# A change to a kernel

A Trainium2 kernel in Tile for eight cores. Each change is traced through the code before it is run; then its result is given, and at the end why.

## The inputs

From the reference program:

~~~python
D_MODEL = 1024
BATCH = 1
SEQ = 256
DEPTH = 2
GRID_W = 64
CTX_LEN = 256
N_MIXERS = 2
N_ATT_LAYERS = (DEPTH + 1) // 2
N_MLSTM_LAYERS = DEPTH // 2
ATT_HEADS = 8
ATT_KV_HEADS = 2
ATT_GROUP = ATT_HEADS // ATT_KV_HEADS
ATT_HEAD_DIM = D_MODEL // ATT_HEADS
ROPE_PAIRS_PER_AXIS = ATT_HEAD_DIM // 4
ROPE_THETA = 10000.0
Q_BLOCK = 128
MLSTM_HEADS = 4
MLSTM_V_DIM = D_MODEL // MLSTM_HEADS
MLSTM_QK_DIM = MLSTM_V_DIM // 2
MLSTM_CONV_W = 3
MLSTM_CHUNK = 64
D_FF = 2816
N_MOD = 9
DEEPNORM_ALPHA = (2.0 * DEPTH) ** 0.25
DEEPNORM_BETA = (8.0 * DEPTH) ** -0.25
LN_EPS = 1e-5
RMS_EPS = 1e-6
kernel_name = "hybrid_gqa_mlstm_macaron_dit"
_drawn_inputs = setup_float32
def setup_float32(seed: int = 0) -> dict:
    key = jax.random.key(0)
    ks = jax.random.split(key, 24)
    D = D_MODEL
    HQK = MLSTM_HEADS * MLSTM_QK_DIM
    HV = MLSTM_HEADS * MLSTM_V_DIM
    att_cols = (ATT_HEADS + 2 * ATT_KV_HEADS) * ATT_HEAD_DIM
    ml_cols = 2 * HQK + HV + D + 4 * MLSTM_HEADS
    def nrm(k, shape, scale):
        return jax.random.normal(k, shape, jnp.float32) * scale
    forget_b = jnp.linspace(3.0, 6.0, MLSTM_HEADS, dtype=jnp.float32)
    gnoise = nrm(ks[15], (N_MLSTM_LAYERS, 4, MLSTM_HEADS), 0.1)
    gate_b = gnoise + jnp.stack([jnp.zeros_like(forget_b), forget_b, jnp.zeros_like(forget_b), forget_b], axis=0)[None]
    return {
        "x": nrm(ks[0], (BATCH, SEQ, D), 1.0),
        "c": nrm(ks[1], (BATCH, D), 1.0),
        "ctx": nrm(ks[2], (BATCH, CTX_LEN, D), 1.0),
        "c_ctx": nrm(ks[3], (D,), 1.0),
        "ada_w": nrm(ks[4], (DEPTH, D, N_MOD * D), 0.5 * D ** -0.5),
        "ada_b": nrm(ks[5], (DEPTH, N_MOD * D), 0.02),
        "ln_g": 1.0 + nrm(ks[6], (DEPTH, 3, D), 0.02),
        "ln_b": nrm(ks[7], (DEPTH, 3, D), 0.02),
        "ffn_w_in": nrm(ks[8], (DEPTH, 2, D, 2 * D_FF), D ** -0.5),
        "ffn_w_out": nrm(ks[9], (DEPTH, 2, D_FF, D), DEEPNORM_BETA * D_FF ** -0.5),
        "att_w_in": nrm(ks[10], (N_ATT_LAYERS, D, att_cols), D ** -0.5),
        "att_q_gain": 1.0 + nrm(ks[11], (N_ATT_LAYERS, ATT_HEAD_DIM), 0.02),
        "att_k_gain": 1.0 + nrm(ks[12], (N_ATT_LAYERS, ATT_HEAD_DIM), 0.02),
        "att_w_out": nrm(ks[13], (N_ATT_LAYERS, D, D), DEEPNORM_BETA * D ** -0.5),
        "ml_w_in": nrm(ks[14], (N_MLSTM_LAYERS, D, ml_cols), D ** -0.5),
        "ml_gate_b": gate_b.reshape(N_MLSTM_LAYERS, 4 * MLSTM_HEADS),
        "ml_conv_w": nrm(ks[16], (N_MLSTM_LAYERS, MLSTM_CONV_W, 2 * HQK), MLSTM_CONV_W ** -0.5),
        "ml_conv_b": nrm(ks[17], (N_MLSTM_LAYERS, 2 * HQK), 0.02),
        "ml_norm_g": 1.0 + nrm(ks[18], (N_MLSTM_LAYERS, D), 0.02),
        "ml_w_out": nrm(ks[19], (N_MLSTM_LAYERS, D, D), DEEPNORM_BETA * D ** -0.5),
    }
def setup_float32(seed=0):
    import zlib
    import numpy as np
    out = dict(_drawn_inputs(seed))
    spreads = {}
    factors = {'ctx': 3.983,
     'ada_b': 6.562,
     'att_q_gain': 23.268,
     'att_k_gain': 28.307,
     'ml_conv_b': 8.0,
     'ml_norm_g': 47.761}
    for name, (base, spread) in spreads.items():
        noise = np.random.default_rng([zlib.crc32(name.encode()), seed]).standard_normal(out[name].shape)
        drawn = base * np.exp(spread * noise) if base else spread * noise
        out[name] = __import__('jax').numpy.asarray(drawn.astype(out[name].dtype))
    for name, factor in factors.items():
        out[name] = (out[name] * factor).astype(out[name].dtype)
    return out
def setup_inputs():
    return {k: jnp.asarray(v).astype(jnp.bfloat16) for k, v in setup_float32(0).items()}
~~~

## The kernel

This version passes the check below. Parts that the changes do not touch are left out, as marked.

~~~python
import numpy as np
from concourse import bass, mybir
BF = mybir.dt.bfloat16
F32 = mybir.dt.float32
I32 = mybir.dt.int32
A = mybir.AluOpType
AF = mybir.ActivationFunctionType
AX = mybir.AxisListType.X
RG = [list(range(8))]
D = 1024
DFF = 2816
FS = 352
ALPHA = 4.0 ** 0.25
LN_EPS = 1e-5
RMS_EPS = 1e-6
BIG = 1e30
RSQRT_MAGIC = float(0x5F3759DF)
def input_shard_spec():
    return {}
def _tables():
    p = np.arange(128)
    s, t = p[:, None], p[None, :]
# ... lines 23 to 41 left out
class _Clock:
    def __init__(self):
        self.t = 0.0
        self.flags = {}
    def flag(self, name, delay):
        self.flags[name] = self.t + delay
    def run(self, gens):
        state = []
        for g in gens:
            state.append([g, None, 0.0, 0.0, 1, 0.0])
        live = [s for s in state if self._step(s, self.t)]
        while live:
            ready = []
            for s in live:
                if s[1] is not None:
                    if s[1] not in self.flags:
                        continue
                    s[2] = max(s[2], self.flags[s[1]])
                    s[3] = s[2]
                    s[1] = None
                    self._resume(s)
                    if s[1] is not None:
                        continue
                ready.append(s)
            ready = [s for s in ready if s[0] is not None]
            live = [s for s in live if s[0] is not None]
            if not ready:
                if not live:
                    break
                continue
            now = [s for s in ready if s[2] <= self.t]
            if now:
                s = min(now, key=lambda s: (s[4], s[3]))
            else:
                s = min(ready, key=lambda s: (s[2], s[4]))
            self.t = max(self.t, s[2]) + s[5]
            if not self._step(s, self.t):
                live.remove(s)
    def _resume(self, s):
        self._step(s, s[2])
    def _step(self, s, t):
# ... lines 83 to 87 left out
        if isinstance(y, str):
            s[1] = y
            s[2] = t
            return True
        urgency, cost, delay = y
        s[2] = t + delay
        if delay > 0 or s[4] != urgency:
            s[3] = s[2]
        s[4], s[5] = urgency, cost
        return True
def kernel(tc, ins, outs):
    nc = tc.nc
    V, S, T, G = nc.vector, nc.scalar, nc.tensor, nc.gpsimd
    consts_np, head_np = _tables()
    consts_d = nc.inline_tensor(consts_np, name="consts_tab")
    head_d = nc.inline_tensor(head_np, name="head_tab")
    pid = nc.sync.partition_id()
    pair = pid // 2
    quad = pid // 4
    other = pair * 4 + 1 - pid
    clk = _Clock()
    w = tc.sbuf_pool(name="w", bufs=1)
    act = tc.sbuf_pool(name="act", bufs=1)
    mid = tc.sbuf_pool(name="mid", bufs=2)
    ps = tc.psum_pool(name="ps", bufs=1)
    with w as w, act as act, mid as mid, ps as ps:
        def bank(tag, bufs, dt=F32, n=512):
            return ps.tile([128, n], dt, tag=tag, bufs=bufs, name=tag)
        loads = []
        def ld(out, in_, gap=3):
            i = nc.sync.dma_start(out=out, in_=in_)
            loads.append(i)
            if gap and len(loads) > gap:
                tc.add_manual_dep(i.ins, loads[-1 - gap].ins.name,
                                  mybir.DependencyInfo(mybir.DependencyClass.Sync, mybir.DependencyReason.DATA),
                                  reason="bounded outstanding loads")
            return i
        rowsA = w.tile([19, 128], BF, name="rowsA")
        ld(rowsA[0:8], ins["c"][0].rearrange("(k q) -> k q", q=128), 0)
        ld(rowsA[8:16], ins["c_ctx"][:].rearrange("(k q) -> k q", q=128), 0)
        adaw0 = w.tile([128, 8, 384], BF, name="adaw0")
        adaw1 = w.tile([128, 8, 768], BF, tag="ada", name="adaw1")
        adaw2 = w.tile([128, 8, 1152], BF, tag="ada", name="adaw2")
        ld(adaw0[:], ins["ada_w"][0][:, bass.ds(pid * 384, 384)].rearrange("(k p) c -> p k c", p=128), 0)
        ld(rowsA[16:19], ins["ada_b"][0][bass.ds(pid * 384, 384)].rearrange("(j q) -> j q", q=128), 0)
        xin = w.tile([128, 4, D], BF, tag="early", name="xin")
        ld(xin[:, 0:2], ins["ctx"][0].rearrange("(b p) d -> p b d", p=128), 0)
        win = [[None] * 2 for _ in range(2)]
        wout = [[None] * 2 for _ in range(2)]
        def load_win(layer, n):
            wi = w.tile([128, 8, 2, FS], BF, tag="win", bufs=3, name=f"win{layer}{n}")
            win[layer][n] = wi
            for h in range(2):
                ld(wi[:, :, h, :],
                   ins["ffn_w_in"][layer, n][:, bass.ds(pid * FS + h * DFF, FS)].rearrange("(k p) c -> p k c", p=128))
        def load_wout(layer, n):
            wo = w.tile([128, 3, D], BF, tag="wout", bufs=3, name=f"wout{layer}{n}")
            wout[layer][n] = wo
            src = ins["ffn_w_out"][layer, n]
            ld(wo[:, 0:2], src[bass.ds(pid * FS, 256), :].rearrange("(c p) d -> p c d", p=128))
            ld(wo[0:96, 2], src[bass.ds(pid * FS + 256, 96), :])
        load_win(0, 0)
        ld(xin[:, 2:4], ins["x"][0].rearrange("(b p) d -> p b d", p=128))
        load_wout(0, 0)
        xown = w.tile([32, 2, D], BF, name="xown")
        ld(xown[:, 0], ins["ctx"][0][bass.ds(pid * 32, 32), :])
        ld(xown[:, 1], ins["x"][0][bass.ds(pid * 32, 32), :])
        rowsB = w.tile([96, 128], BF, name="rowsB")
        ld(rowsB[0:48], ins["ln_g"][:].rearrange("l n (k q) -> (l n k) q", q=128))
        ld(rowsB[48:96], ins["ln_b"][:].rearrange("l n (k q) -> (l n k) q", q=128))
        rowsC = w.tile([24, 128], BF, name="rowsC")
        ld(rowsC[0:6], ins["ada_b"][0][bass.ds(pid * 768 + 3072, 768)].rearrange("(j q) -> j q", q=128))
        ld(rowsC[6:15], ins["ada_b"][1][bass.ds(pid * 1152, 1152)].rearrange("(j q) -> j q", q=128))
        for h in range(2):
            ld(adaw1[:, 4 * h:4 * h + 4],
               ins["ada_w"][0][512 * h:512 * h + 512, bass.ds(pid * 768 + 3072, 768)].rearrange("(k p) c -> p k c", p=128))
        watt = w.tile([128, 8, 384], BF, name="watt")
        aw = ins["att_w_in"][0]
        for i, off in enumerate([pid * 128, quad * 128 + 1024, quad * 128 + 1280]):
            ld(watt[:, :, i * 128:(i + 1) * 128], aw[:, bass.ds(off, 128)].rearrange("(k p) c -> p k c", p=128))
        gains = w.tile([128, 2, 128], BF, name="gains")
        ld(gains[:, 0], ins["att_q_gain"][0].partition_broadcast(128))
        ld(gains[:, 1], ins["att_k_gain"][0].partition_broadcast(128))
        cst = w.tile([128, 10, 128], F32, name="cst")
        ld(cst[:], consts_d[:].rearrange("p (a b) -> p a b", a=10))
        watto = w.tile([128, D], BF, name="watto")
        ld(watto[:], ins["att_w_out"][0][bass.ds(pid * 128, 128), :])
        load_win(0, 1)
        load_wout(0, 1)
        for h in range(4):
            ld(adaw2[:, 2 * h:2 * h + 2],
               ins["ada_w"][1][256 * h:256 * h + 256, bass.ds(pid * 1152, 1152)].rearrange("(k p) c -> p k c", p=128))
        for j in range(3):
            ld(rowsC[15 + 2 * j:17 + 2 * j],
               ins["ml_conv_w"][0][j].rearrange("(h q) -> h q", h=2)[:, bass.ds(pair * 128, 128)])
        ld(rowsC[21:23], ins["ml_conv_b"][0].rearrange("(h q) -> h q", h=2)[:, bass.ds(pair * 128, 128)])
        ld(rowsC[23:24], ins["ml_norm_g"][0:1, bass.ds(pid * 128, 128)])
        load_win(1, 0)
        load_wout(1, 0)
        mw = ins["ml_w_in"][0]
        wv = w.tile([128, 8, 272], BF, name="wv")
        ld(wv[:, :, 0:128], mw[:, bass.ds(pid * 128 + 1024, 128)].rearrange("(k p) c -> p k c", p=128))
        ld(wv[:, :, 128:256], mw[:, bass.ds(other * 128 + 1024, 128)].rearrange("(k p) c -> p k c", p=128))
        ld(wv[:, :, 256:272], mw[:, 3072:3088].rearrange("(k p) c -> p k c", p=128))
        wqko = w.tile([128, 8, 3, 128], BF, name="wqko")
        for i, off in enumerate([pair * 128, pair * 128 + 512, pid * 128 + 2048]):
            ld(wqko[:, :, i], mw[:, bass.ds(off, 128)].rearrange("(k p) c -> p k c", p=128))
        gateb = w.tile([128, 16], BF, name="gateb")
        ld(gateb[:], ins["ml_gate_b"][0].partition_broadcast(128))
        headm = w.tile([128, 16], F32, name="headm")
        ld(headm[:], head_d[bass.ds(pid, 1), :].rearrange("a b -> (a b)").partition_broadcast(128))
        wmlo = w.tile([128, D], BF, name="wmlo")
        ld(wmlo[:], ins["ml_w_out"][0][bass.ds(pid * 128, 128), :])
        load_win(1, 1)
        load_wout(1, 1)
        ident = w.tile([128, 128], BF, name="ident")
        G.memset(ident[:], 1.0)
        G.affine_select(out=ident[:], in_=ident[:], compare_op=A.is_equal, fill=0.0, base=0,
                        pattern=[[-1, 128]], channel_multiplier=1)
        onesm = w.tile([128, 128], BF, name="onesm")
        V.memset(onesm[:], 1.0 / D)
        zeros = w.tile([128, 512], F32, name="zeros")
        V.memset(zeros[:], 0.0)
        onesf = w.tile([128, 128], F32, name="onesf")
        V.memset(onesf[:], 1.0)
        def rsqrt(v, shape, tag, iters, fill=()):
            fill = list(fill)
            y = mid.tile(shape, F32, tag=tag + "y", name=tag + "y")
            t = mid.tile(shape, F32, tag=tag + "t", name=tag + "t")
            V.tensor_scalar(y[:].bitcast(I32), v.bitcast(I32), -0.5, RSQRT_MAGIC - float(1 << 22), A.mult, A.add)
            for _ in range(iters):
                V.tensor_tensor(t[:], y[:], y[:], A.mult)
                if fill:
                    fill.pop(0)()
                V.tensor_tensor(t[:], t[:], v, A.mult)
                if fill:
                    fill.pop(0)()
                V.scalar_tensor_tensor(y[:], t[:], 1.5, y[:], A.subtract, A.mult)
            for f in fill:
                f()
            return y
        def exchange(dst, src, stream, **pat):
            with tc.collective(replica_groups=RG, shared_outs=[dst], sems=1, stream=stream) as cc:
                (recv,) = cc.sems
                inc = cc.remote_dma_broadcast_einops(dst, src, remote_sem=recv, **pat)
                cc.wait_inc(recv, inc, acquire=[dst])
        cs = w.tile([128, 8, 2], BF, name="cs")
        vecA = w.tile([128, 19], F32, name="vecA")
        vecC = w.tile([128, 24], F32, name="vecC")
        def cond():
            pt = bank("tp", 1, BF, 1024)
            T.transpose(pt[:, 0:19], rowsA[:], ident[0:19, 0:19])
            V.tensor_copy(vecA[:], pt[:, 0:19])
            sil = w.tile([128, 16], F32, name="sil")
            S.activation(sil[:], vecA[:, 0:16], AF.Tanh, scale=0.5)
            V.scalar_tensor_tensor(sil[:], sil[:], 1.0, vecA[:, 0:16], A.add, A.mult)
            V.tensor_scalar(cs[:, :, 1], sil[:, 0:8], 0.5, None, A.mult)
            V.tensor_scalar(cs[:, :, 0], sil[:, 8:16], 0.5, None, A.mult)
        parts = []
        def ada_part(n, wt, vec, lo, name):
            pm = bank("sm", 2)
            pmv = pm[:, 0:2 * n].rearrange("p (m s) -> p m s", s=2)
            for j in range(n):
                if j % 3 == 0:
                    yield 2, 0.8, 0
                for k in range(8):
                    T.matmul(pmv[:, j], lhsT=wt[:, k, j * 128:(j + 1) * 128], rhs=cs[:, k], start=(k == 0), stop=(k == 7))
            snd = w.tile([128, n, 2], F32, name="mods" + name)
            V.tensor_tensor(snd[:], pmv, vec.unsqueeze(2).to_broadcast([128, n, 2]), A.add)
            rcv = w.tile([128, n, 8, 2], F32, name="modr" + name)
            exchange(rcv[:].rearrange("p m d s -> p (m d s)").rearrange("p (r f) -> p r f", r=8),
                     snd[:].rearrange("p m s -> p (m s)"), "m", repeat="R p f -> S p R f")
            parts.append((lo, lo + n, rcv))
        def mod(layer, m, s):
            j = layer * 9 + m
            for lo, hi, t in parts:
                if lo <= j < hi:
                    return t[:, j - lo, :, s]
            raise KeyError(j)
        def gate_vec(layer, m, coef, s):
            g = w.tile([128, 8], F32, name=f"gate{layer}{m}{s}")
            V.tensor_scalar(g[:], mod(layer, m, s), coef, None, A.mult)
            return g
        hs = [w.tile([128, 2, 8, 32], BF, name=f"hs{s}") for s in range(2)]
        sc0 = w.tile([128, 8, 2], F32, name="sc0")
        xm = [None, None]
        def residual(s, ha):
            G.tensor_copy(hs[s][:, 0], ha)
            G.tensor_tensor(hs[s][:, 1], ha, hs[s][:, 0], A.subtract)
        def turn(s):
            pts = []
            for half in range(2):
                pt = bank("tp", 1, BF, 1024) if (s, half) == (1, 1) else bank("mm", 3, BF, 1024)
                for d4 in range(4):
                    d = half * 4 + d4
                    for b in range(2):
                        T.transpose(pt[:, d4 * 256 + b * 128:d4 * 256 + b * 128 + 128],
                                    xin[:, 2 * s + b, d * 128:(d + 1) * 128], ident[:])
                pts.append(pt)
            return pts
        def initial(s, pts):
            modA = parts[0][2]
            x = act.tile([128, 8, 8, 32], BF, tag=f"xm{s}", name=f"xm{s}")
            for half in range(2):
                for d4 in range(4):
                    d = half * 4 + d4
                    o = x[:, :, d, :]
                    i = pts[half][:, d4 * 256:(d4 + 1) * 256].rearrange("p (r t) -> p r t", r=8)
                    if d % 2 == 0:
                        S.activation(o, i, AF.Identity, scale=sc0[:, d, s:s + 1], bias=modA[:, 0, d, s:s + 1])
                    else:
                        V.tensor_scalar(o, i, sc0[:, d, s:s + 1], modA[:, 0, d, s:s + 1], A.mult, A.add)
            xm[s] = x
        def own(s):
            pt = bank("tp", 1, BF, 1024)
            for d in range(8):
                T.transpose(pt[:, d * 32:(d + 1) * 32], xown[:, s, d * 128:(d + 1) * 128], ident[0:32, 0:32])
            ha = mid.tile([128, 8, 32], F32, tag="ha", name="ha")
            V.tensor_scalar(ha[:], pt[:, 0:256].rearrange("p (d t) -> p d t", d=8), ALPHA, None, A.mult)
            residual(s, ha[:])
        lnv = w.tile([128, 96], F32, name="lnv")
        lna = w.tile([128, 96], F32, name="lna")
        def vectors():
            pt = bank("tp", 1, BF, 1024)
            T.transpose(pt[:, 0:96], rowsB[:], ident[0:96, 0:96])
            V.tensor_copy(lnv[:], pt[:, 0:96])
            V.tensor_scalar(lna[:], lnv[:], ALPHA, None, A.mult)
        def vectors_c(lo, hi):
            pt = bank("tp", 1, BF, 1024)
            T.transpose(pt[:, 0:hi], rowsC[0:hi], ident[0:hi, 0:hi])
            V.tensor_copy(vecC[:, lo:hi], pt[:, lo:hi])
        def ln_g(l, n, t):
            return t[:, (l * 3 + n) * 8:(l * 3 + n) * 8 + 8]
        def ln_b(l, n, t):
            return t[:, 48 + (l * 3 + n) * 8:48 + (l * 3 + n) * 8 + 8]
        def prep_next(s, l, n, l2, m2):
            g1 = w.tile([128, 8], F32, name=f"g1_{l}{n}{s}")
            b1 = w.tile([128, 8], F32, name=f"b1_{l}{n}{s}")
            V.scalar_tensor_tensor(g1[:], mod(l2, m2 + 1, s), 1.0, ln_g(l, n, lnv), A.add, A.mult)
            V.scalar_tensor_tensor(b1[:], mod(l2, m2 + 1, s), 1.0, ln_b(l, n, lnv), A.add, A.mult)
            V.tensor_tensor(b1[:], b1[:], mod(l2, m2, s), A.add)
            return g1[:], b1[:]
        def project_out(s, lhs, rhs, gate):
            snd = act.tile([128, 8, 8, 32], BF, tag=f"snd{s}", name=f"snd{s}")
            n = len(lhs)
            py = {}
            def mm(d, ks):
                if d % 2 == 0 and 0 in ks:
                    py[d // 2] = bank("y", 2)
                for k in ks:
                    T.matmul(py[d // 2][:, (d % 2) * 256:(d % 2 + 1) * 256], lhsT=lhs[k][:, d * 128:(d + 1) * 128],
                             rhs=rhs[k], start=(k == 0), stop=(k == n - 1))
            def out(dp):
                for i in range(2):
                    d = dp * 2 + i
                    src = py[dp][:, i * 256:(i + 1) * 256].rearrange("p (r t) -> p r t", r=8)
                    if i == 0:
                        S.activation(snd[:, :, d, :], src, AF.Copy, scale=gate[:, d:d + 1])
                    else:
                        V.tensor_scalar(snd[:, :, d, :], src, gate[:, d:d + 1], None, A.mult)
            every = list(range(n))
            yield 1, 0.12 * (2 * n - 2), 0
            mm(0, every[:-1])
            mm(2, every[:-1])
            yield 1, 0.12 * (2 * n + 2), 0
            mm(0, every[-1:])
            mm(1, every)
            out(0)
            mm(2, every[-1:])
            mm(3, every)
            out(1)
            for dp in range(2, 4):
                yield 1, 0.12 * 2 * n, 0
                mm(2 * dp, every)
                mm(2 * dp + 1, every)
                out(dp)
            rcv = act.tile([128, 8, 256], BF, tag=f"rcv{s}", name=f"rcv{s}")
            exchange(rcv[:], snd[:].rearrange("p s d t -> p s (d t)"), s, rearrange="R p S f -> S p R f")
            rc[s] = rcv
        rc = [None, None]
        def bt(ap):
            return ap.unsqueeze(1).to_broadcast([128, 8, 32])
        def bd(ap):
            return ap.unsqueeze(2).to_broadcast([128, 8, 32])
        def norm(s, l, n, g1, b1, last=False, keep=True):
            rcv = rc[s]
            yield 0, 1.1, 3.1
            pz = bank("sm", 2)
            for i in range(2):
                T.matmul(pz[:, 0:256], lhsT=ident[:], rhs=hs[s][:, i], start=(i == 0), stop=False)
            for r in range(8):
                T.matmul(pz[:, 0:256], lhsT=ident[:], rhs=rcv[:, r], start=False, stop=(r == 7))
            z = mid.tile([128, 2, 8, 32], BF, tag="z", name="z")
            pzv = pz[:, 0:256].rearrange("p (d t) -> p d t", d=8)
            with tc.high_priority():
                S.activation(z[:, 1], pzv, AF.Square, scale=0.5 ** 0.5)
                V.tensor_copy(z[:, 0], pzv)
            yield 0, 0.3, 0.6
            pst = pz[:, 256:320]
            for d in range(8):
                T.matmul(pst, lhsT=onesm[:], rhs=z[:, :, d, :], start=(d == 0), stop=(d == 7))
            mean, e2 = pst[:, 0:32], pst[:, 32:64]
            with tc.high_priority():
                v = mid.tile([128, 32], F32, tag="v", name="v")
                mc = mid.tile([128, 32], F32, tag="mc", name="mc")
                zc = mid.tile([128, 8, 32], F32, tag="zc", name="zc")
                zg = mid.tile([128, 8, 32], F32, tag="zg", name="zg")
                V.tensor_copy(mc[:], mean)
                V.scalar_tensor_tensor(v[:], mc[:], 0.5, mc[:], A.mult, A.mult)
                V.tensor_tensor(v[:], e2, v[:], A.subtract)
                V.tensor_scalar(v[:], v[:], 0.0, 0.5 * LN_EPS, A.max, A.add)
                y = rsqrt(v[:], [128, 32], "ln", 2, [
                    lambda: V.tensor_tensor(zc[:], pzv, bt(mc[:]), A.subtract),
                    lambda: V.tensor_tensor(zg[:], zc[:], bd(g1), A.mult)])
                V.tensor_tensor(zg[:], zg[:], bt(y[:]), A.mult)
                xo = act.tile([128, 8, 32], BF, tag=f"xo{s}", name=f"xo{s}")
                V.tensor_tensor(xo[:], zg[:], bd(b1), A.add)
                if last:
                    fin.append(xo)
                    return
                x = act.tile([128, 8, 8, 32], BF, tag=f"xm{s}", name=f"xm{s}")
                exchange(x[:].rearrange("p r d t -> p r (d t)"), xo[:].rearrange("p d t -> p (d t)"), s,
                         repeat="R p f -> S p R f")
            if keep:
                ha = mid.tile([128, 8, 32], F32, tag="ha", name="ha")
                G.tensor_tensor(ha[:], zc[:], bt(y[:]), A.mult)
                G.tensor_tensor(ha[:], ha[:], bd(ln_g(l, n, lna)), A.mult)
                G.tensor_tensor(ha[:], ha[:], bd(ln_b(l, n, lna)), A.add)
                residual(s, ha[:])
            xm[s] = x
        fin = []
        def ffn(s, l, n, gate, delay):
            wi, wo = win[l][n], wout[l][n]
            a = []
            for f in range(3):
                fw = 128 if f < 2 else 96
                pu = []
                for part in range(2):
                    yield 1, 0.96, delay
                    delay = 0
                    p = bank("mm", 3)
                    for k in range(8):
                        T.matmul(p[0:fw, 0:256], lhsT=wi[:, k, part, f * 128:f * 128 + fw],
                                 rhs=xm[s][:, :, k, :], start=(k == 0), stop=(k == 7))
                    pu.append(p)
                    if part == 0:
                        th = mid.tile([128, 256], F32, tag="th", name="th")
                        S.activation(th[0:fw], p[0:fw, 0:256], AF.Tanh, scale=0.5)
                        V.scalar_tensor_tensor(th[0:fw], th[0:fw], 1.0, p[0:fw, 0:256], A.add, A.mult)
                g = act.tile([128, 256], BF, tag=f"a{f}{s}", name=f"a{f}{s}")
                V.tensor_tensor(g[0:fw], th[0:fw], pu[1][0:fw, 0:256], A.mult)
                a.append(g[0:fw])
            yield from project_out(s, [wo[:, 0], wo[:, 1], wo[0:96, 2]], a, gate)
        kT = w.tile([128, 4, 128], BF, name="kT")
        vA = w.tile([128, 4, 128], BF, name="vA")
        qT = w.tile([128, 4, 128], BF, name="qT")
        ropes = w.tile([128, 2, 2, 256], F32, name="ropes")
        gainf = w.tile([128, 2, 128], F32, name="gainf")
        def att_tables():
            G.tensor_copy(gainf[:], gains[:])
            sw = gainf[:].rearrange("p i (a h j) -> p i a h j", a=2, h=2)
            for b in range(2):
                for i in range(2):
                    G.tensor_tensor(ropes[:, b, 0, i * 128:(i + 1) * 128], cst[:, 6 + b], gainf[:, i], A.mult)
                    sv = cst[:, 8 + b].rearrange("p (a h j) -> p a h j", a=2, h=2)
                    ov = ropes[:, b, 1, i * 128:(i + 1) * 128].rearrange("p (a h j) -> p a h j", a=2, h=2)
                    for hh in range(2):
                        G.tensor_tensor(ov[:, :, hh], sv[:, :, hh], sw[:, i, :, 1 - hh], A.mult)
        def by_token(s):
            x = act.tile([128, 2, 8, 128], BF, tag="xt", name="xt")
            for b in range(2):
                i = xm[s][:, 4 * b:4 * b + 4].rearrange("p r d t -> p d r t")
                o = x[:, b].rearrange("p d (r t) -> p d r t", r=4)
                V.tensor_copy(o[:, 0:4], i[:, 0:4])
                S.copy(o[:, 4:8], i[:, 4:8])
            return x
        def att_qkv(s, delay):
            xt = by_token(s)
            ss = mid.tile([128, 4], F32, tag="ass", name="ass")
            rot = mid.tile([128, 2, 256], F32, tag="rot", name="rot")
            r2 = mid.tile([128, 256], F32, tag="r2", name="r2")
            for b in range(2):
                blk = 2 * s + b
                yield 1, 1.4, delay + 0.8
                delay = -0.8
                pq = bank("mm", 3)
                for k in range(8):
                    T.matmul(pq[:, 0:384], lhsT=xt[:, b, k], rhs=watt[:, k], start=(k == 0), stop=(k == 7))
                sq = mid.tile([128, 128], F32, tag="asq", name="asq")
                for i in range(2):
                    S.activation(sq[:], pq[:, i * 128:(i + 1) * 128], AF.Square, accum_out=ss[:, 2 * b + i:2 * b + i + 1])
                S.copy(vA[:, blk], pq[:, 256:384])
                if s == 0:
                    V.tensor_tensor(rot[:, b], pq[:, 0:256], gainf[:].rearrange("p i f -> p (i f)"), A.mult)
                else:
                    V.tensor_tensor(rot[:, b], pq[:, 0:256], ropes[:, b, 0], A.mult)
                    sv = pq[:, 0:256].rearrange("p (a h j) -> p a h j", h=2, j=32)
# ... lines 485 to 490 left out
            qk = mid.tile([128, 4, 128], BF, tag="qk", name="qk")
            for j in range(4):
                src = rot[:, j // 2, (j % 2) * 128:(j % 2 + 1) * 128]
                if j % 2 == 0:
                    V.tensor_scalar(qk[:, j], src, r[:, j:j + 1], None, A.mult)
                else:
                    S.activation(qk[:, j], src, AF.Copy, scale=r[:, j:j + 1])
            yield 0, 0.4, 4.2
            pt = bank("tp", 1, BF, 1024)
            for i in range(2):
                for b in range(2):
                    T.transpose(pt[:, (2 * i + b) * 128:(2 * i + b + 1) * 128], qk[:, 2 * b + i], ident[:])
            V.tensor_copy(qT[:, 2 * s:2 * s + 2], pt[:, 0:256].rearrange("p (b t) -> p b t", b=2))
            S.copy(kT[:, 2 * s:2 * s + 2], pt[:, 256:512].rearrange("p (b t) -> p b t", b=2))
        def att_mix(s):
            nk = 2 if s == 0 else 4
            scale = 128.0 ** -0.5
            pT = mid.tile([128, 4, 256], BF, tag="pT", name="pT")
            pes = []
            yield 0, 0.5, 0.5
            for b in range(2):
# ... lines 512 to 514 left out
                mx = mid.tile([128, 3], F32, tag="mx", name="mx")
                V.tensor_reduce(mx[:, 0:1], pscore[:, 0:nk * 128], AX, A.max)
                V.tensor_scalar(mx[:, 0:1], mx[:, 0:1], -scale, None, A.mult)
                pe = mid.tile([128, 512], BF, tag="pe", name="pe")
# ... lines 519 to 534 left out
            o = act.tile([128, 256], BF, tag="attn_o", name="attn_o")
# ... lines 536 to 538 left out
        qM = w.tile([128, 256], BF, name="qM")
        kM = w.tile([128, 4, 128], BF, name="kM")
        vM = w.tile([128, 4, 258], BF, name="vM")
        V.memset(vM[:, :, 256:258], 1.0)
        late = w.tile([128, 2048], F32, tag="early", name="late")
        og = late[:, 1792:2048]
        gts = w.tile([128, 4, 4], F32, name="gts")
        gbh = w.tile([128, 16], F32, name="gbh")
        def conv_silu(src, j, out):
            c = mid.tile([128, 256], F32, tag="cv", name="cv")
            V.tensor_scalar(c[:], src, vecC[:, 17 + j:18 + j], vecC[:, 21 + j:22 + j], A.mult, A.add)
            V.scalar_tensor_tensor(c[:, 1:256], src[:, 0:255], vecC[:, 15 + j:16 + j], c[:, 1:256], A.mult, A.add)
            V.scalar_tensor_tensor(c[:, 0:255], src[:, 1:256], vecC[:, 19 + j:20 + j], c[:, 0:255], A.mult, A.add)
            th = mid.tile([128, 256], F32, tag="th", name="th")
            S.activation(th[:], c[:], AF.Tanh, scale=0.5)
            V.scalar_tensor_tensor(out, th[:], 1.0, c[:], A.add, A.mult)
        def ml_proj(s, delay):
            x = xm[s]
            xt = by_token(s)
            for b in range(2):
                yield 1, 1.1, delay + 0.8
                delay = -0.8
                pv = bank("mm", 3)
                for k in range(8):
                    T.matmul(pv[:, 0:272], lhsT=xt[:, b, k], rhs=wv[:, k], start=(k == 0), stop=(k == 7))
                gg = mid.tile([128, 16], F32, tag="gg", name="gg")
                V.tensor_tensor(gg[:], pv[:, 256:272], gateb[:], A.add)
                V.tensor_tensor(gg[:], gg[:], headm[:], A.mult)
                V.tensor_reduce(gts[:, :, 2 * s + b:2 * s + b + 1], gg[:].rearrange("p (g h) -> p g h", g=4), AX, A.add)
                S.copy(vM[:, 2 * s + b, 0:256], pv[:, 0:256])
            yield 1, 0.96, 0
            pk = bank("mm", 3)
            for k in range(8):
                T.matmul(pk[:, 0:256], lhsT=wqko[:, k, 1], rhs=x[:, :, k, :], start=(k == 0), stop=(k == 7))
            conv_silu(pk[:, 0:256], 1, kM[:, 2 * s:2 * s + 2].rearrange("p b t -> p (b t)"))
            if s == 1:
                yield 1, 0.96, 0
                pq = bank("mm", 3)
                for k in range(8):
                    T.matmul(pq[:, 0:256], lhsT=wqko[:, k, 0], rhs=x[:, :, k, :], start=(k == 0), stop=(k == 7))
                conv_silu(pq[:, 0:256], 0, qM[:])
                yield 1, 0.96, 0
                po = bank("mm", 3)
                for k in range(8):
                    T.matmul(po[:, 0:256], lhsT=wqko[:, k, 2], rhs=x[:, :, k, :], start=(k == 0), stop=(k == 7))
                S.activation(og, po[:, 0:256], AF.Tanh, scale=0.5)
        ORD = ([0, 1, 2, 3], [1, 0, 3, 2])
        def ml_mix():
            lf = w.tile([128, 2, 4], F32, name="lf")
            ig = w.tile([128, 2, 4], F32, name="ig")
            z = w.tile([128, 2, 4], F32, name="lfz")
# ... lines 590 to 595 left out
            S.activation(z[:], z[:], AF.Ln, bias=onesf[:, 0:1])
            V.scalar_tensor_tensor(lf[:], lf[:], 0.0, z[:], A.min, A.subtract)
            pre = w.tile([128, 2, 4], F32, name="pre")
            V.memset(pre[:, :, 0:1], 0.0)
            for j in range(1, 4):
                V.tensor_tensor(pre[:, :, j:j + 1], pre[:, :, j - 1:j], lf[:, :, j - 1:j], A.add)
            pF = bank("sm", 2)
            for di in range(2):
                T.matmul(pF[:, di * 4:di * 4 + 4], lhsT=cst[:, 2 + di], rhs=lf[:, di], start=True, stop=False)
                T.matmul(pF[:, di * 4:di * 4 + 4], lhsT=onesf[:], rhs=pre[:, di], start=False, stop=True)
            Fc = w.tile([128, 2, 4], F32, name="Fc")
            V.tensor_copy(Fc[:], pF[:, 0:8].rearrange("p (a b) -> p a b", a=2))
            gs = w.tile([128, 2, 4], F32, name="gs")
            V.tensor_tensor(gs[:], ig[:], Fc[:], A.subtract)
            M = []
            for di in range(2):
                pg = bank("mm", 3)
                for j in range(4):
                    dg = mid.tile([128, 128], F32, tag="dg", name="dg")
# ... lines 615 to 618 left out
                if di == 1:
                    mr = late[:, 1024:1280]
                    V.tensor_copy(mr, m[:, 511:255:-1])
                    M.append(mr)
                else:
                    M.append(m[:, 256:512])
            pM = bank("sm", 2)
            for di in range(2):
                for tb in range(2):
                    T.matmul(pM[:, di * 2 + tb:di * 2 + tb + 1], lhsT=M[di][0:1, tb * 128:(tb + 1) * 128],
                             rhs=onesf[0:1, 0:1], start=True, stop=True)
            fl = w.tile([128, 2, 2], F32, name="fl")
            for di in range(2):
                for tb in range(2):
                    j = ORD[di].index(2 + tb)
                    V.tensor_tensor(fl[:, di, tb:tb + 1], Fc[:, di, j:j + 1], pM[:, di * 2 + tb:di * 2 + tb + 1], A.add)
            S.activation(fl[:], fl[:], AF.Exp, scale=-1.0)
            dm = late[:, 1280:1792].rearrange("p (a b t) -> p a b t", a=2, b=2)
            for di in range(2):
                for tb in range(2):
                    V.tensor_tensor(dm[:, di, tb], M[di][:, tb * 128:(tb + 1) * 128], cst[:, 4 + di], A.add)
            P = [[None] * 4 for _ in range(2)]
            sscale = 0.25 * 128.0 ** -0.5
            for b in range(4):
                pS = bank("mm", 3)
                T.matmul(pS[:, 0:256], lhsT=kM[:, b], rhs=qM[:], start=True, stop=True)
                for di in range(2):
                    j = ORD[di].index(b)
                    wt = mid.tile([128, 256], F32, tag="wt", name="wt")
                    pp = w.tile([128, 256], BF, name=f"P{di}{b}")
                    bias = gs[:, di, j:j + 1]
                    if b < 2:
                        lo, hi = 0, 256
                        S.activation(wt[:], M[di], AF.Exp, scale=-1.0, bias=bias)
                    else:
                        tb = b - 2
                        S.activation(wt[:, tb * 128:(tb + 1) * 128], dm[:, di, tb], AF.Exp, scale=-1.0, bias=bias)
                        lo, hi = tb * 128, tb * 128 + 128
                        if (di == 0 and tb == 0) or (di == 1 and tb == 1):
                            ob = 1 - tb
                            S.activation(wt[:, ob * 128:(ob + 1) * 128], M[di][:, ob * 128:(ob + 1) * 128], AF.Exp,
                                         scale=-1.0, bias=bias)
                            lo, hi = 0, 256
                    V.scalar_tensor_tensor(pp[:, lo:hi], pS[:, lo:hi], sscale, wt[:, lo:hi], A.mult, A.mult)
                    P[di][b] = pp
            hh = w.tile([128, 2, 256], F32, name="hh")
            for tb in range(2):
                den = mid.tile([128, 2], F32, tag="den", name="den")
                ph = []
                for di in range(2):
                    p = bank("mm", 3)
                    blocks = [0, 1, 2 + tb] + ([2] if (di == 0 and tb == 1) else []) + (
                        [3] if (di == 1 and tb == 0) else [])
                    for i, b in enumerate(blocks):
                        T.matmul(p[:, 0:257], lhsT=P[di][b][:, tb * 128:(tb + 1) * 128], rhs=vM[:, b, 0:257],
                                 start=(i == 0), stop=(i == len(blocks) - 1))
                    S.activation(den[:, di:di + 1], p[:, 256:257], AF.Abs)
                    ph.append(p)
# ... lines 677 to 680 left out
            mv = w.tile([128, 2, 2], F32, name="mv")
            for tb in range(2):
                bs = mid.tile([128, 6], F32, tag="bs", name="bs")
                V.bn_stats(bs[:], hh[:, tb])
                V.bn_aggr(mv[:, tb], bs[:])
            vv = w.tile([128, 2], F32, name="vv")
            V.tensor_scalar(vv[:], mv[:, :, 1], LN_EPS, 0.5, A.add, A.mult)
            r = rsqrt(vv[:], [128, 2], "rml", 2)
            pt = bank("tp", 1, BF, 1024)
            for tb in range(2):
                hn = mid.tile([128, 128], BF, tag="hn", name="hn")
                V.tensor_scalar(hn[:], hh[:, tb, 0:128], mv[:, tb, 0:1], r[:, tb:tb + 1], A.subtract, A.mult)
                T.transpose(pt[:, tb * 128:(tb + 1) * 128], hn[:], ident[:])
            V.tensor_scalar(og, og, 1.0, vecC[:, 23:24], A.add, A.mult)
            o = act.tile([128, 256], BF, tag="ml_o", name="ml_o")
            V.tensor_tensor(o[:], pt[:, 0:256], og, A.mult)
            return o
        def ctx():
            pts = turn(0)
            yield "modA"
            initial(0, pts)
            yield from ffn(0, 0, 0, gate_vec(0, 2, 0.25, 0), 1.5)
            own(0)
            yield "modB"
            yield from norm(0, 0, 0, *prep_next(0, 0, 0, 0, 3))
            yield from att_qkv(0, 6.0)
            clk.flag("ctx_kv", 0.0)
            yield from att_mix(0)
            yield from project_out(0, [watto[:]], [att_o[0][:]], gate_vec(0, 5, 1.0, 0))
            yield from norm(0, 0, 1, *prep_next(0, 0, 1, 0, 6))
            yield from ffn(0, 0, 1, gate_vec(0, 8, 0.25, 0), 6.0)
            yield "modC"
            yield from norm(0, 0, 2, *prep_next(0, 0, 2, 1, 0))
            yield from ffn(0, 1, 0, gate_vec(1, 2, 0.25, 0), 6.0)
            yield from norm(0, 1, 0, *prep_next(0, 1, 0, 1, 3), keep=False)
            yield from ml_proj(0, 6.0)
            clk.flag("ctx_ml", 0.0)
        def lat():
            pts = turn(1)
            yield "modA"
            initial(1, pts)
            yield from ffn(1, 0, 0, gate_vec(0, 2, 0.25, 1), 3.0)
            own(1)
            yield "modB"
            yield from norm(1, 0, 0, *prep_next(1, 0, 0, 0, 3))
            yield from att_qkv(1, 6.0)
            yield "ctx_kv"
            yield from att_mix(1)
            yield from project_out(1, [watto[:]], [att_o[1][:]], gate_vec(0, 5, 1.0, 1))
            yield from norm(1, 0, 1, *prep_next(1, 0, 1, 0, 6))
            yield from ffn(1, 0, 1, gate_vec(0, 8, 0.25, 1), 6.0)
            yield "modC"
            yield from norm(1, 0, 2, *prep_next(1, 0, 2, 1, 0))
            yield from ffn(1, 1, 0, gate_vec(1, 2, 0.25, 1), 6.0)
            yield from norm(1, 1, 0, *prep_next(1, 1, 0, 1, 3))
            yield from ml_proj(1, 6.0)
            yield "ctx_ml"
            yield 1, 8.0, 0
            o = ml_mix()
            yield from project_out(1, [wmlo[:]], [o[:]], gate_vec(1, 5, 0.5, 1))
            yield from norm(1, 1, 1, *prep_next(1, 1, 1, 1, 6))
            yield from ffn(1, 1, 1, gate_vec(1, 8, 0.25, 1), 6.0)
            yield from norm(1, 1, 2, ln_g(1, 2, lnv), ln_b(1, 2, lnv), last=True)
        def ada():
            cond()
            yield from ada_part(3, adaw0, vecA[:, 16:19], 0, "A")
            V.tensor_scalar(sc0[:], parts[0][2][:, 1], 1.0, None, A.add)
            clk.flag("modA", 3.0)
            yield 2, 0.1, 6.0
            vectors()
            vectors_c(0, 15)
            yield from ada_part(6, adaw1, vecC[:, 0:6], 3, "B")
            clk.flag("modB", 0.0)
            att_tables()
            yield 2, 0.1, 16.0
            yield from ada_part(9, adaw2, vecC[:, 6:15], 9, "C")
            clk.flag("modC", 0.0)
            vectors_c(15, 24)
        with tc.manual_schedule(engines={mybir.EngineType.PE}):
            clk.run([ada(), ctx(), lat()])
            pt = bank("tp", 1, BF, 1024)
            for d in range(8):
                T.transpose(pt[0:32, d * 128:(d + 1) * 128], fin[0][:, d, :], ident[:])
        fo = w.tile([32, D], BF, name="fo")
        V.tensor_copy(fo[:], pt[0:32, :])
        fall = w.tile([32, 8, D], BF, tag="ada", name="fall")
        exchange(fall[:], fo[:], 1, repeat="R p f -> S p R f")
        nc.sync.dma_start(out=outs[0][0].rearrange("(r t) d -> t r d", r=8), in_=fall[:])
~~~

## The check

Each version is built for the chip and then run in the instruction-level simulator with its race detector on. The run must end, and the outputs must be finite and agree with the reference within bounds. A version can fail by a data race, a semaphore race, a deadlock, NaN or inf, wrong values, a read of memory that it has not written, or a refusal by the build. The simulator fills memory that was never written with NaN and refuses most reads of bytes that still belong to an earlier tile. Tile gives a tile its slot at its first write; tiles of one tag take their slots in the order in which the code first writes them, while other ready work may be reordered; a deadlock over slots is found when the kernel is built. The race detector takes semaphore waits and drains, with what follows from them, as order. Queue order serves between TensorE's matmuls and transposes, except in the row-tile case below; on another engine it does not order a compute instruction's write after an earlier compute instruction's read, whatever the distance. It also counts as data races, when nothing orders them, two engines on one PSUM bank and 32-partition quadrant, reads included; two matmuls from different row tiles of one tiling mode into one bank and quadrant; and two Pool instructions in which different Q7 cores both read or both write the same 16 partitions, the cores being counted from each operand's start partition. A wait on an engine's compute instruction covers its earlier compute instructions. Most reads of SBUF or PSUM bytes last written under another tensor's name are refused, padding included.

## Change 1, to the kernel above

~~~diff
--- before.py
+++ after.py
@@ -114,24 +114,27 @@
         def bank(tag, bufs, dt=F32, n=512):
             return ps.tile([128, n], dt, tag=tag, bufs=bufs, name=tag)
         loads = []
+        started = 0
         def ld(out, in_, gap=3):
             i = nc.sync.dma_start(out=out, in_=in_)
             loads.append(i)
-            if gap and len(loads) > gap:
+            if gap and len(loads) > gap + started + 3:
                 tc.add_manual_dep(i.ins, loads[-1 - gap].ins.name,
                                   mybir.DependencyInfo(mybir.DependencyClass.Sync, mybir.DependencyReason.DATA),
                                   reason="bounded outstanding loads")
             return i
-        rowsA = w.tile([19, 128], BF, name="rowsA")
-        ld(rowsA[0:8], ins["c"][0].rearrange("(k q) -> k q", q=128), 0)
-        ld(rowsA[8:16], ins["c_ctx"][:].rearrange("(k q) -> k q", q=128), 0)
+        rowsA = w.tile([16, 128], BF, name="rowsA")
+        nc.scalar.dma_start(out=rowsA[0:8], in_=ins["c"][0].rearrange("(k q) -> k q", q=128))
+        nc.scalar.dma_start(out=rowsA[8:16], in_=ins["c_ctx"][:].rearrange("(k q) -> k q", q=128))
         adaw0 = w.tile([128, 8, 384], BF, name="adaw0")
         adaw1 = w.tile([128, 8, 768], BF, tag="ada", name="adaw1")
         adaw2 = w.tile([128, 8, 1152], BF, tag="ada", name="adaw2")
         ld(adaw0[:], ins["ada_w"][0][:, bass.ds(pid * 384, 384)].rearrange("(k p) c -> p k c", p=128), 0)
-        ld(rowsA[16:19], ins["ada_b"][0][bass.ds(pid * 384, 384)].rearrange("(j q) -> j q", q=128), 0)
+        rowsA2 = w.tile([3, 128], BF, name="rowsA2")
+        ld(rowsA2[:], ins["ada_b"][0][bass.ds(pid * 384, 384)].rearrange("(j q) -> j q", q=128), 0)
         xin = w.tile([128, 4, D], BF, tag="early", name="xin")
         ld(xin[:, 0:2], ins["ctx"][0].rearrange("(b p) d -> p b d", p=128), 0)
+        started = len(loads)
         win = [[None] * 2 for _ in range(2)]
         wout = [[None] * 2 for _ in range(2)]
         def load_win(layer, n):
@@ -236,20 +239,24 @@
         vecC = w.tile([128, 24], F32, name="vecC")
         def cond():
             pt = bank("tp", 1, BF, 1024)
-            T.transpose(pt[:, 0:19], rowsA[:], ident[0:19, 0:19])
-            V.tensor_copy(vecA[:], pt[:, 0:19])
+            T.transpose(pt[:, 0:16], rowsA[:], ident[0:16, 0:16])
+            V.tensor_copy(vecA[:, 0:16], pt[:, 0:16])
             sil = w.tile([128, 16], F32, name="sil")
             S.activation(sil[:], vecA[:, 0:16], AF.Tanh, scale=0.5)
             V.scalar_tensor_tensor(sil[:], sil[:], 1.0, vecA[:, 0:16], A.add, A.mult)
             V.tensor_scalar(cs[:, :, 1], sil[:, 0:8], 0.5, None, A.mult)
             V.tensor_scalar(cs[:, :, 0], sil[:, 8:16], 0.5, None, A.mult)
+            pt = bank("tp", 1, BF, 1024)
+            T.transpose(pt[:, 0:3], rowsA2[:], ident[0:3, 0:3])
+            V.tensor_copy(vecA[:, 16:19], pt[:, 0:3])
         parts = []
-        def ada_part(n, wt, vec, lo, name):
+        def ada_part(n, wt, vec, lo, name, delay):
             pm = bank("sm", 2)
             pmv = pm[:, 0:2 * n].rearrange("p (m s) -> p m s", s=2)
             for j in range(n):
                 if j % 3 == 0:
-                    yield 2, 0.8, 0
+                    yield 0, 0.8, delay
+                    delay = 0
                 for k in range(8):
                     T.matmul(pmv[:, j], lhsT=wt[:, k, j * 128:(j + 1) * 128], rhs=cs[:, k], start=(k == 0), stop=(k == 7))
             snd = w.tile([128, n, 2], F32, name="mods" + name)
@@ -277,7 +284,7 @@
         def turn(s):
             pts = []
             for half in range(2):
-                pt = bank("tp", 1, BF, 1024) if (s, half) == (1, 1) else bank("mm", 3, BF, 1024)
+                pt = bank("y", 2, BF, 1024)
                 for d4 in range(4):
                     d = half * 4 + d4
                     for b in range(2):
@@ -333,7 +340,7 @@
             py = {}
             def mm(d, ks):
                 if d % 2 == 0 and 0 in ks:
-                    py[d // 2] = bank("y", 2)
+                    py[d // 2] = bank("mm", 3) if d == 4 else bank("y", 2)
                 for k in ks:
                     T.matmul(py[d // 2][:, (d % 2) * 256:(d % 2 + 1) * 256], lhsT=lhs[k][:, d * 128:(d + 1) * 128],
                              rhs=rhs[k], start=(k == 0), stop=(k == n - 1))
@@ -346,19 +353,12 @@
                     else:
                         V.tensor_scalar(snd[:, :, d, :], src, gate[:, d:d + 1], None, A.mult)
             every = list(range(n))
-            yield 1, 0.12 * (2 * n - 2), 0
-            mm(0, every[:-1])
-            mm(2, every[:-1])
-            yield 1, 0.12 * (2 * n + 2), 0
-            mm(0, every[-1:])
-            mm(1, every)
-            out(0)
-            mm(2, every[-1:])
-            mm(3, every)
-            out(1)
-            for dp in range(2, 4):
-                yield 1, 0.12 * 2 * n, 0
-                mm(2 * dp, every)
+            yield 1, 0.12 * (3 * n - 3), 0
+            for d in (0, 2, 4):
+                mm(d, every[:-1])
+            for dp in range(4):
+                yield 1, 0.12 * (n + 1 if dp < 3 else 2 * n), 0
+                mm(2 * dp, every[-1:] if dp < 3 else every)
                 mm(2 * dp + 1, every)
                 out(dp)
             rcv = act.tile([128, 8, 256], BF, tag=f"rcv{s}", name=f"rcv{s}")
@@ -389,11 +389,11 @@
             mean, e2 = pst[:, 0:32], pst[:, 32:64]
             with tc.high_priority():
                 v = mid.tile([128, 32], F32, tag="v", name="v")
-                mc = mid.tile([128, 32], F32, tag="mc", name="mc")
                 zc = mid.tile([128, 8, 32], F32, tag="zc", name="zc")
                 zg = mid.tile([128, 8, 32], F32, tag="zg", name="zg")
+                mc = mid.tile([128, 32], F32, tag="mc", name="mc")
+                S.activation(v[:], mean, AF.Square, scale=0.5 ** 0.5)
                 V.tensor_copy(mc[:], mean)
-                V.scalar_tensor_tensor(v[:], mc[:], 0.5, mc[:], A.mult, A.mult)
                 V.tensor_tensor(v[:], e2, v[:], A.subtract)
                 V.tensor_scalar(v[:], v[:], 0.0, 0.5 * LN_EPS, A.max, A.add)
                 y = rsqrt(v[:], [128, 32], "ln", 2, [
@@ -696,9 +696,11 @@
             V.tensor_tensor(o[:], pt[:, 0:256], og, A.mult)
             return o
         def ctx():
+            yield 0, 1.7, 1.0
             pts = turn(0)
             yield "modA"
             initial(0, pts)
+            clk.flag("lat_in", 4.5)
             yield from ffn(0, 0, 0, gate_vec(0, 2, 0.25, 0), 1.5)
             own(0)
             yield "modB"
@@ -716,8 +718,9 @@
             yield from ml_proj(0, 6.0)
             clk.flag("ctx_ml", 0.0)
         def lat():
+            yield "lat_in"
+            yield 0, 1.7, 0
             pts = turn(1)
-            yield "modA"
             initial(1, pts)
             yield from ffn(1, 0, 0, gate_vec(0, 2, 0.25, 1), 3.0)
             own(1)
@@ -743,20 +746,19 @@
             yield from norm(1, 1, 2, ln_g(1, 2, lnv), ln_b(1, 2, lnv), last=True)
         def ada():
             cond()
-            yield from ada_part(3, adaw0, vecA[:, 16:19], 0, "A")
+            yield from ada_part(3, adaw0, vecA[:, 16:19], 0, "A", 0)
             V.tensor_scalar(sc0[:], parts[0][2][:, 1], 1.0, None, A.add)
             clk.flag("modA", 3.0)
-            yield 2, 0.1, 6.0
+            yield 0, 0.3, 13.0
             vectors()
             vectors_c(0, 15)
-            yield from ada_part(6, adaw1, vecC[:, 0:6], 3, "B")
+            yield from ada_part(6, adaw1, vecC[:, 0:6], 3, "B", 0)
             clk.flag("modB", 0.0)
             att_tables()
-            yield 2, 0.1, 16.0
-            yield from ada_part(9, adaw2, vecC[:, 6:15], 9, "C")
+            yield from ada_part(9, adaw2, vecC[:, 6:15], 9, "C", 34.0)
             clk.flag("modC", 0.0)
             vectors_c(15, 24)
-        with tc.manual_schedule(engines={mybir.EngineType.PE}):
+        with tc.manual_schedule(engines={mybir.EngineType.PE, mybir.EngineType.Pool}):
             clk.run([ada(), ctx(), lat()])
             pt = bank("tp", 1, BF, 1024)
             for d in range(8):
~~~

### Trace

1. Hunks in order.
- `ld`: gap rule becomes `len(loads) > gap + started + 3`. `rowsA` shrinks to 16 rows loaded from the ACT queue. New `rowsA2` [3,128].
- `cond`: two transposes into tag `tp` (1 slot); `vecA` is written in two pieces.
- `ada_part`: urgency 0, new `delay`; its `sm` bank is unchanged.
- `turn`: both halves on tag `y` (2 slots).
- `project_out`: d=4 takes an `mm` bank; the chunks are regrouped.
- `norm`: ScalarE squares the mean from PSUM into `v`.
- `ctx`, `lat`, `ada`: new delays and flag `lat_in`. Pool joins the manual schedule.

2. Is `started` bound when `ld` runs? It is assigned in `kernel` before the first call and read as a closure. The first three calls pass gap 0, so the value read afterwards is `len(loads)` = 3 (adaw0, rowsA2, xin). The first dependency comes at load 10, on `loads[-4]`, an earlier load. No index leaves the list.

3. Who writes `vecA` 0:19? `rowsA[0:8]` and `[8:16]` come from two plain ACT-queue copies, and the Trainium skill's DMA page allows plain copies on that queue. Columns 0:16 come from the first transpose. Columns 16:19 come from `rowsA2`, through `ident[0:3, 0:3]`. Three bf16 columns is an odd count: the PSUM page says the half-word after the last element is zeroed, and only `pt[:, 0:3]` is read. The second `tp` tile waits for the first copy, which depends only on an earlier transpose. Closed.

4. Clock, by hand. Start: ada (0, 0.8) ready at 0, ctx (0, 1.7) at 1.0, lat on `lat_in`. Ada runs to 0.8: part A, flag modA = 3.8, next ready at 13.8. Ctx runs to 2.7: `turn(0)`. It resumes at 3.8 with `initial(0)`, and `lat_in` = 2.7 + 4.5 = 7.2. Its ffn is ready at 5.3, with chunks ending at 6.26 and 7.22. Lat (urgency 0) then runs to 8.92: `turn(1)`, `initial(1)`.

5. Can `turn(1)` ask for `y` while ctx holds both slots? `turn(0)`'s readers are in `initial(0)`, already issued. Ctx reaches `project_out` only after its sixth ffn chunk, at 12.76, and its first writes there come at 13.48. `turn(1)` and `initial(1)` are written in one step with no yield between, so they hold nothing across a switch. Dropping lat's `yield "modA"` is covered too: `lat_in` is raised after `initial(0)`, so `parts[0]` and `sc0` exist.

6. Part B: ada, ready at 13.8, enters after ctx's chunk ending 13.96 and runs to 14.26, 15.06 and 15.86. Ctx holds at that point one `y` and one `mm` bank; ada uses `tp` and `sm`. No norm has started, since both streams wait on modB. `rowsB`, `rowsC[0:15]` and adaw1 are loaded ahead of adaw2, the load that needs adaw1's slot. No cycle.

7. Can ada's urgency 0 put three tiles on the two `sm` slots? Part C is ready at 15.86 + 34 = 49.86. A norm holds `pz` across one yield of 0.6. Three live tiles would need both norms inside that window when C starts. By hand ctx's first norm is ready at 20.64 and lat's at 30.68; ctx's second falls roughly in the high forties. Lat's qkv starts at 41.54 and its transposes near 48.6, so its second norm is well after C. C's three chunks run back to back, because ada keeps the oldest s[3] among urgency 0. At most two `sm` tiles from these printed users. Bank uses inside att_mix are partly left out and do not enter the count.

8. `project_out` with n=3: `mm(d, [0,1])` for d = 0, 2, 4 opens y, y, mm. Then dp=0 finishes d=0 with k=2 before d=1 starts in the same bank, so no `start` clears an open group. At dp=3, d=6 takes `every` and a `y` bank freed by `out(0)`, already written. With n=1, `every[:-1]` is empty: no bank is taken early, and `every[-1:]` = [0] allocates each in turn. All eight d are written to `snd`.

9. Can two streams hold these banks together? Yields inside have urgency 1 and delay 0, so s[3] stays from the ffn start and the older stream continues. A switch needs urgency 0: norm uses `sm`, the qkv transposes use `tp`. The remaining preemptor is att_mix, whose bank lines are left out; while one `mm` is held, two stay free. The printed lines show no cycle.

10. Does `S.activation(v[:], mean, AF.Square...)` collide with `V.tensor_copy(mc[:], mean)`? Both read one bank. Both are tile accesses, and Tile serialises two engines on the same bank, as it must for the printed pair that reads `pzv` in the same function. Value: (mean·√0.5)² = 0.5·mean², the removed expression. `v` is written by ScalarE before VectorE subtracts it from `e2`, an ordinary tracked dependency.

11. Does program order on Pool create a cycle? Pool work is the residuals, the `ha` chain, `att_tables` and whatever the exchanges place there. Each depends on code written earlier. `att_tables` waits for `gains` and `cst`, which load before adaw2 and need nothing later. Every core issues the same order, so sends precede the matching receives everywhere. Pool touches no PSUM here.

12. Vectors: `modB` follows `vectors`, so `lnv` is ready for norm; `vectors_c(15, 24)` follows C, ahead of `ml_proj` and `ml_mix` and their `vecC[:, 15:24]` reads.

13. Weighing: no certain fault appears. The riskiest new access is `turn(1)` on tag `y`, closed by `initial(1, pts)` directly after it and by ctx not reaching `project_out` until later. Possible remaining faults are slot deadlocks through the left-out att_mix lines, or a tighter `sm` coincidence than step 7 counted. The forecast is a pass.

Verdict before the run: it passes the check (chance of passing: 77 in 100).

### Result

The version passed the check.

## Why change 1 passed

A near version was refused by the build:

~~~text
AssertionError: scalar_tensor_tensor: in0 and in1 cannot both be in PSUM; an instruction reads at most one non-scalar input from PSUM (copy one to SBUF first)
~~~

From that version to this one:

~~~diff
--- before.py
+++ after.py
@@ -392,9 +392,11 @@
                 zc = mid.tile([128, 8, 32], F32, tag="zc", name="zc")
                 zg = mid.tile([128, 8, 32], F32, tag="zg", name="zg")
-                V.scalar_tensor_tensor(v[:], mean, 0.5, mean, A.mult, A.mult)
+                mc = mid.tile([128, 32], F32, tag="mc", name="mc")
+                S.activation(v[:], mean, AF.Square, scale=0.5 ** 0.5)
+                V.tensor_copy(mc[:], mean)
                 V.tensor_tensor(v[:], e2, v[:], A.subtract)
                 V.tensor_scalar(v[:], v[:], 0.0, 0.5 * LN_EPS, A.max, A.add)
                 y = rsqrt(v[:], [128, 32], "ln", 2, [
-                    lambda: V.tensor_tensor(zc[:], pzv, bt(mean), A.subtract),
+                    lambda: V.tensor_tensor(zc[:], pzv, bt(mc[:]), A.subtract),
                     lambda: V.tensor_tensor(zg[:], zc[:], bd(g1), A.mult)])
                 V.tensor_tensor(zg[:], zg[:], bt(y[:]), A.mult)
~~~

The easiest place to break is the rewritten mean and variance in `norm`. `mean` and `e2` are slices of `pst`, itself a slice of the PSUM bank `pz`, and `pzv` lies in that bank too. The near version squared the mean with `V.scalar_tensor_tensor(v[:], mean, 0.5, mean, A.mult, A.mult)`: in0 and in1 are both PSUM tensors, and the build's message refuses exactly that. Its `V.tensor_tensor(zc[:], pzv, bt(mean), A.subtract)` has two PSUM inputs as well; the build stopped before reporting it.

The deciding rule is in the message and in the Trainium skill's PSUM page: a VectorE instruction takes at most one tensor input from PSUM. This version keeps it. `S.activation(v[:], mean, AF.Square, scale=0.5 ** 0.5)` reads one PSUM input on ScalarE and gives 0.5·mean². `V.tensor_copy(mc[:], mean)` moves the mean to SBUF, so the later subtraction pairs `pzv` with `bt(mc[:])`. `V.tensor_tensor(v[:], e2, v[:], A.subtract)` pairs PSUM with SBUF.

The two reads of `mean` on different engines share a bank; Tile orders same-bank accesses within one tensor, and the race detector passed them. Slot order on `y`, `mm` and `sm` also built without a deadlock.

On a chip. No chip run of this version is shown, and a pass in the simulator leaves that open.

The trace in hindsight. The forecast was right. Step 10 came nearest: it checked the bank sharing, the value and the order of `v`, but did not count PSUM inputs per VectorE instruction, the rule the near version broke.

Step 9's "s[3] stays from the ffn start" holds where `ffn` calls `project_out`: `_step` sets s[3] to the ready time of the first ffn chunk, and the later yields keep urgency 1 and delay 0. It is false for the calls after `att_mix`, whose printed `yield 0, 0.5, 0.5` sets s[3] anew. Step 9's "The remaining preemptor is att_mix" is false too: `ada`'s chunks have urgency 0 and use `tp` and `sm`, and `turn(1)` runs at urgency 0 on `y`; steps 5 to 7 treat these.

Step 7's reason that ada "keeps the oldest s[3] among urgency 0" is not shown. By its own times lat's transposes end near 49, so `att_mix(1)` would be ready near 49.4, ahead of C's 49.86, and its later yields may be among the left-out lines.

Steps 7 and 9 rested on left-out att_mix lines and on rough hand times. The pass settles their slot-deadlock doubts for this build.

To carry over. When a change moves a statistic's computation onto PSUM slices, count the PSUM tensor inputs of each VectorE instruction that uses them, broadcasts included, and find the SBUF copy that keeps it to one.
